# A change to a kernel

A Trainium2 kernel in Tile. Each change is traced through the code before it is run; then its result is given, and at the end why.

## The inputs

From the reference program:

~~~python
D_MODEL = 1024
BATCH = 1
SEQ = 1024
DEPTH = 2
GRID_W = 64
CTX_LEN = 256
NORM_EPS = 1e-6
F32 = jnp.float32
D_CONV = 512
D_RWKV = 512
RWKV_HEAD = 64
RWKV_HEADS = D_RWKV // RWKV_HEAD
RWKV_DECAY_RANK = 64
RWKV_ICLR_RANK = 64
RWKV_GATE_RANK = 128
RWKV_LN_EPS = 64e-5
D_NAT = 512
NAT_HEAD = 64
NAT_HEADS = D_NAT // NAT_HEAD
NAT_ROWS = 8
NAT_COLS = 16
GLA_HEADS = 4
GLA_DK = 64
GLA_DV = 128
D_GLA_K = GLA_HEADS * GLA_DK
D_GLA_V = GLA_HEADS * GLA_DV
GLA_GATE_RANK = 16
GLA_GATE_TEMP = 16.0
GLA_CHUNK = 64
ROPE_BASE = 10000.0
N_EXPERTS = 16
D_EXPERT = 1536
EC_CAPACITY_FACTOR = 2
EVEN_SPLIT = [D_CONV, D_CONV, D_CONV, D_RWKV, D_RWKV, D_RWKV, RWKV_DECAY_RANK, RWKV_ICLR_RANK, RWKV_GATE_RANK]
ODD_SPLIT = [D_NAT, D_NAT, D_NAT, D_GLA_K, D_GLA_K, D_GLA_V, D_GLA_V, GLA_GATE_RANK]
EVEN_IN = sum(EVEN_SPLIT)
ODD_IN = sum(ODD_SPLIT)
kernel_name = 'hybrid_diffusion_conv_rwkv7_natten_gla_ecmoe'
_first_inputs = setup_inputs
_narrow_inputs = setup_inputs
~~~

The reference program's inputs, by name, type and shape:

~~~text
x: float32 [1, 1024, 1024]
c: float32 [1, 1024]
ctx: float32 [1, 256, 1024]
c_ctx: float32 [1024]
ada_w: float32 [2, 1024, 6144]
ada_b: float32 [2, 6144]
norm1_g: float32 [2, 1024]
norm2_g: float32 [2, 1024]
ev_w_in: float32 [1, 1024, 3328]
ev_w_out: float32 [1, 1024, 1024]
conv_w: float32 [1, 3, 512]
rw_k_k: float32 [1, 512]
rw_k_a: float32 [1, 512]
rw_r_k: float32 [1, 8, 64]
rw_w0: float32 [1, 2, 512]
rw_w_up: float32 [1, 2, 64, 512]
rw_a0: float32 [1, 2, 512]
rw_a_up: float32 [1, 2, 64, 512]
rw_g_up: float32 [1, 128, 512]
rw_ln_g: float32 [1, 512]
rw_ln_b: float32 [1, 512]
od_w_in: float32 [1, 1024, 3088]
od_w_out: float32 [1, 1024, 1024]
nat_qn_g: float32 [1, 64]
nat_kn_g: float32 [1, 64]
nat_rpb: float32 [1, 8, 15, 31]
gla_a_up: float32 [1, 2, 16, 256]
gla_a_b: float32 [1, 2, 256]
gla_ln_g: float32 [1, 128]
moe_router: float32 [2, 1024, 16]
moe_w1: float32 [2, 16, 1024, 1536]
moe_w3: float32 [2, 16, 1024, 1536]
moe_w2: float32 [2, 16, 1536, 1024]
~~~

## The kernel

This version passes the check below. Parts that the changes do not touch are left out, as marked.

~~~python
from contextlib import ExitStack
from itertools import chain, islice, zip_longest
import numpy as np
import concourse.bass as bass
import concourse.tile as tile
from concourse import mybir
FT = mybir.dt.float32
I32 = mybir.dt.int32
U32 = mybir.dt.uint32
BF = mybir.dt.bfloat16
FR = mybir.dt.float32r
AF = mybir.ActivationFunctionType
OP = mybir.AluOpType
AX = mybir.AxisListType
PSUM = bass.MemoryType.PSUM
DRAM = bass.MemoryType.DRAM
D = 1024
LC, LL = 256, 1024
LT = LC + LL
NTT = LT // 128
NCH = LT // 64
# ... lines 22 to 27 left out
for _name, _w in (("conv", 12), ("kk", 4), ("ka", 4), ("rk", 4),
# ... lines 29 to 35 left out
                  ("mask0", 128), ("mask1", 128), ("scan", 512)):
    CC[_name] = _n
    _n += _w
NCC = _n
# ... lines 40 to 45 stand in the diff
    inv = (np.float32(10000.0) ** (-np.arange(16, dtype=np.float32) / np.float32(16))).astype(np.float32)
    pos = np.where((f // 32)[:, None] == 0, (t // 64)[None, :], (t % 64)[None, :]).astype(np.float32)
    ang = (pos * inv[f % 16][:, None]).astype(np.float32).astype(np.float64)
    return np.concatenate([np.cos(ang), np.sin(ang)], 1).astype(np.float32)
def gla_masks():
    j, i = np.arange(64)[:, None], np.arange(64)[None, :]
    out = np.zeros((2, 64, NLV, 64), np.float32)
    for d in range(2):
        for n, B in enumerate((32, 16, 8)):
            lo, hi = (j, i) if d == 0 else (i, j)
            out[d, :, n, :] = (lo // (2 * B) == hi // (2 * B)) & (lo % (2 * B) < B) & (hi % (2 * B) >= B)
        out[d, :, 3, :] = (i // 8 == j // 8) & ((j <= i) if d == 0 else (j >= i))
    return np.ascontiguousarray(out.reshape(2, 64, NLV * 64))
def nat_masks():
    out = np.zeros((8, 128, 384), np.float32)
    q, k = np.arange(128), np.arange(384)
    for R in range(2):
        for j in range(4):
            qr, qc = (8 * R + 7 - q // 16)[:, None], (16 * j + 15 - q % 16)[:, None]
            kr, kc = (KR[R] + k // 32)[None, :], (KB[j] + k % 32)[None, :]
            rs, cs = np.clip(qr - 4, 0, 8), np.clip(qc - 8, 0, 48)
            ok = (kr >= rs) & (kr < rs + 8) & (kc >= cs) & (kc < cs + 16)
            out[4 * R + j] = np.where(ok, 0.0, -1e30)
    return out
def rot_table():
    m = np.zeros((128, 128), np.float32)
    for f in range(128):
        lo = f % 32 < 16
        m[f + 16 if lo else f - 16, f] = -1.0 if lo else 1.0
    return m
def const_table():
# ... lines 77 to 90 left out
        o = CC[f"mask{d}"]
        c[:, o:o + 128] = np.where(np.arange(128)[None, :] < 64, ts < tt, ts <= tt)
    sc = np.ones(512, np.float32)
    sc[::64] = 0.0
# ... lines 95 to 114 stand in the diff
    def setup(self, es):
        nc, tc, I = self.nc, self.tc, self.I
        self.cp = cp = es.enter_context(tc.tile_pool(name="const", bufs=1))
        self.dp = es.enter_context(tc.tile_pool(name="dram", bufs=1, space=DRAM))
        self.pc = cp.tile([128, NPC], FT, name="pc")
        nc.sync.dma_start(self.pc, I["pcol"])
        self.cst = cp.tile([128, NCC], FT, name="cst")
# ... lines 122 to 124 left out
        self.eps = cp.tile([128, 4], FT, name="eps")
        for i, v in enumerate((EPS, 1e-12, 64e-5)):
            nc.vector.memset(self.eps[:, i:i + 1], v)
        sc = cp.tile([128, 8, 32], FT, name="silu")
        nc.vector.memset(sc, 0.0)
        for j, n in enumerate(("c", "cc")):
            nc.scalar.activation(sc[:, :, j], self.pcv(n, 8), AF.Silu)
        self.silu = sc
        self.modD = [self.dp.tile([6, 2, 2, 512], FT, name=f"mod{l}") for l in range(2)]
    def pcv(self, n, w, off=0):
        return self.pc[:, PC[n] + off:PC[n] + off + w]
    def ada(self, l, chunks, nk, wp, rp, pp):
        nc, I = self.nc, self.I
        row = lambda src, off: bass.AP(tensor=src.tensor, offset=src.offset + off, ap=[[0, 2], [1, 512]])
        for ch in chunks:
            kind, half = ch // 2, ch % 2
            ps = pp.tile([128, 512], FT, name="adaps")
            for k0 in range(0, 8, nk):
                w = wp.tile([128, nk, 512], FT, name="adaw")
                src = I["ada_w"][l, k0 * 128:(k0 + nk) * 128, ch * 512:(ch + 1) * 512]
                nc.sync.dma_start(w, src.rearrange("(k p) f -> p k f", p=128))
                for k in range(k0, k0 + nk):
                    g = k % 4
                    nc.tensor.matmul(ps[32 * g:32 * g + 32, :], self.silu[:, k, :], w[:, k - k0, :], start=k < 4,
                                     stop=k >= 4)
                if k0 + nk < 8:
                    yield
            rows = rp.tile([128, 512], FT, name="adarow")
            nc.scalar.activation(rows, ps, AF.Copy)
            b = rp.tile([2, 512], FT, name="adab")
            nc.sync.dma_start(b, row(I["ada_b"], l * 6 * D + ch * 512))
            pb = pp.tile([2, 512], FT, name="adaps")
            nc.tensor.matmul(pb, self.cst[:, CC["sel"]:CC["sel"] + 2], rows, start=True, stop=True)
            nc.vector.tensor_tensor(b, b, pb, OP.add)
            if kind in (1, 4):
                g = rp.tile([2, 512], FT, name="adag")
                nc.sync.dma_start(g, row(I["norm1_g" if kind == 1 else "norm2_g"], l * D + half * 512))
# ... lines 162 to 167 stand in the diff
        nc = self.nc
        ss = sp.tile([128, 2], FT, name="ss")
        nc.scalar.activation(xn, xt, AF.Square, accum_out=ss[:, 0:1])
        nc.scalar.activation(ss[:, 1:2], ss[:, 0:1], AF.Sqrt, bias=self.eps[:, 0:1], scale=1.0 / D)
# ... lines 172 to 174 left out
        nc.vector.tensor_tensor(xn, xn, B, OP.add)
    def split(self, src, hi, lo):
        self.nc.scalar.activation(hi, src, AF.Copy)
        self.nc.vector.tensor_tensor(lo, src, hi.bitcast(FT), OP.subtract)
    def mm3(self, ps, a, b, start, stop, **kw):
        for i, (x, y) in enumerate(((0, 0), (1, 0), (0, 1))):
            self.nc.tensor.matmul(ps, a[x], b[y], start=start and i == 0, stop=stop and i == 2, **kw)
    def transpose8(self, xn, pp):
        for k0 in range(0, 8, 4):
            pt = pp.tile([128, 4, 128], FT, name="tp")
            for k in range(k0, k0 + 4):
                self.nc.tensor.transpose(pt[:, k - k0, :], xn[:, k * 128:(k + 1) * 128], self.ident)
            yield slice(k0, k0 + 4), pt
    def hidden(self, l, lat_src, ctx_src, hT, rp, xp, sp, pp):
        nc = self.nc
        A, B = ([self.mod_row(rp, l, k, j) for j in range(2)] for k in (1, 0))
# ... lines 191 to 200 left out
    def proj_tile(self, hT, w, c, pp, blks=None):
        nc = self.nc
        for b0, bn in blks or self.BLK:
            ps = pp.tile([128, 512], FT, name="pj")
            for k in range(8):
                self.mm3(ps[:, :bn], [x[:, k, c * 128:(c + 1) * 128] for x in w], [h[:, k, b0:b0 + bn] for h in hT],
                         k == 0, k == 7)
            yield b0, bn, ps
    def load_w(self, wp, src, c0, n, name="wch"):
        w = wp.tile([128, 8, n], FT, name=name, bufs=1)
        self.nc.sync.dma_start(w, src[:, c0:c0 + n].rearrange("(k p) f -> p k f", p=128))
        hl = [wp.tile([128, 8, n], FR, name=name + x) for x in "hl"]
        self.split(w, *hl)
        return hl
    def project_rows(self, hT, w, n, dst, tp, pp):
        for t in range(NTT):
            ps = pp.tile([128, 512], FT, name="pj")
            for k in range(8):
                self.mm3(ps[:, :n], [h[:, k, t * 128:(t + 1) * 128] for h in hT], [x[:, k, :] for x in w], k == 0, k == 7)
            v = tp.tile([128, n], FT, name="v")
            self.nc.scalar.activation(v, ps[:, :n], AF.Copy)
            self.nc.sync.dma_start(dst[t * 128:(t + 1) * 128, :], v)
    def even_project(self):
        nc, tc, I = self.nc, self.tc, self.I
        W = I["ev_w_in"][0]
        dp = self.dp
        self.rD = dp.tile([NTT, 128, 512], FT, name="rD")
        self.kD = dp.tile([NTT, 128, 512], FT, name="kD")
        self.nkD = dp.tile([NTT, 128, 512], FT, name="nkD")
        self.vD = dp.tile([LT, 512], FT, name="vD")
        self.cvD = dp.tile([4, 128, LT], FT, name="cvD")
        self.bonD = dp.tile([128, NTT * 8], FT, name="bonD")
        with ExitStack() as es:
            P = lambda n, b, **k: es.enter_context(tc.tile_pool(name=n, bufs=b, **k))
            hp, wp = P("hT", 1), P("w", 2)
            pp = P("pp", 3, space=PSUM)
            p2 = P("pp2", 2, space=PSUM)
            hT = [hp.tile([128, 8, LT], FR, name="hT" + x) for x in "hl"]
            with ExitStack() as e2:
                P2 = lambda n, b, **k: e2.enter_context(tc.tile_pool(name=n, bufs=b, **k))
                rp, xp, sp, ap_ = P2("hr", 1), P2("hx", 2), P2("hs", 2), P2("hps", 2, space=PSUM)
# ... lines 242 to 249 stand in the diff
                    cb = col // 256 * 256
                    if cb not in w:
# ... lines 252 to 257 stand in the diff
                psb = p2.tile([128, NTT, 2, 8], FT, name="adaps")
                store = lambda d, f, src: nc.sync.dma_start(d[:, :, f * 128:(f + 1) * 128].rearrange("t p n -> p t n"),
                                                            src.rearrange("p (t n) -> p t n", n=128))
                def sums(i, f, s):
# ... lines 262 to 264 left out
                for f, wt, c in tiles(2048, 4):
                    for b0, bn, ps in self.proj_tile(hT, wt, c, pp):
                        nc.scalar.activation(k[:, f, b0:b0 + bn], ps[:, :bn], AF.Copy)
                    store(self.kD, f, k[:, f, :])
                    a = tp.tile([128, LT], FT, name="sqa")
                    nc.scalar.activation(a, k[:, f, :], AF.Square, scale=self.pcv("kk", 1, f))
                    sums(0, f, a)
                for f, wt, c in tiles(1536, 4):
                    r = tp.tile([128, LT], FT, name="r")
                    for b0, bn, ps in self.proj_tile(hT, wt, c, pp):
                        nc.scalar.activation(r[:, b0:b0 + bn], ps[:, :bn], AF.Copy)
                    store(self.rD, f, r)
                    a = tp.tile([128, LT], FT, name="sqa")
# ... lines 278 to 282 left out
                rs = rp.tile([128, NTT, 8], FT, name="rs")
                nc.vector.reciprocal(rs, sm[:, :, 0, :])
                rsT = rp.tile([8, LT], FT, name="rsT")
                for t in range(NTT):
                    pt = p2.tile([8, 128], FT, name="adaps")
                    nc.tensor.transpose(pt, rs[:, t, :], self.ident)
                    nc.vector.tensor_copy(rsT[:, t * 128:(t + 1) * 128], pt)
                for f in range(4):
                    nk = tp.tile([128, LT], FT, name="sqa")
                    for b0, bn in self.BLK:
                        ps = pp.tile([128, 512], FT, name="pj")
                        nc.tensor.matmul(ps[:, :bn], self.cst[0:8, CC["nselh"] + 128 * f:CC["nselh"] + 128 * f + 128],
                                         rsT[:, b0:b0 + bn], start=True, stop=True)
                        nc.vector.scalar_tensor_tensor(nk[:, b0:b0 + bn], k[:, f, b0:b0 + bn], self.pcv("kk", 1, f),
                                                       ps[:, :bn], op0=OP.mult, op1=OP.mult)
# ... lines 298 to 303 stand in the diff
                for b0, bn, ps in self.proj_tile(hT, wt, c, pp):
                    s = slice(b0, b0 + bn)
                    xw = tp.tile([128, 512], FT, name="xw")
                    if f == 0:
                        nc.scalar.activation(xw[0:64, :bn], ps[0:64, :bn], AF.Tanh)
                        nc.vector.tensor_copy(xw[64:128, :bn], ps[64:128, :bn])
                        nc.sync.dma_start(self.XWA[:, :, s].rearrange("a p n -> (a p) n"), xw[:, :bn])
# ... lines 311 to 336 stand in the diff
        self.yD = [dp.tile([LT, 512], FT, name=f"yD{d}") for d in range(2)]
        Ld = dp.tile([10, 64, 1024], FT, name="Ld")
        Gd = dp.tile([10, 4, 32, 16, 32], FT, name="Gd")
        es = ExitStack()
# ... lines 341 to 347 stand in the diff
            s1 = P("rws1", 1)
            pr = P("rwpr", 2, space=PSUM)
# ... lines 350 to 358 stand in the diff
                nc.sync.dma_start(wup[d][0:64, :], I["rw_w_up"][0, d])
# ... lines 360 to 369 stand in the diff
            TD = {}
            def prep(d, g):
                T = g if d == 0 else (1 - g if g < 2 else 11 - g)
                V = (lambda x: x) if d == 0 else (lambda x: x[:, :, ::-1])
                r3, k3, n3 = (ld.tile([128, 4, 128], FT, name=n) for n in ("lr", "lk", "ln"))
# ... lines 375 to 377 left out
                xwa = ld.tile([65, 2, 128], FT, name="lx")
                nc.gpsimd.memset(xwa[64:65], 1.0)
                nc.sync.dma_start(xwa[0:64], self.XWA[:, :, tok].rearrange("a p n -> p a n"))
                s = tm.tile([128, 4, 128], FT, name="s")
                a = tm.tile([128, 4, 128], FT, name="a")
                for dst, X, up in ((s, xwa[:, 0], wup), (a, xwa[:, 1], aup)):
                    ps = pr.tile([128, 4, 128], FT, name="pr")
                    for f in range(4):
                        nc.tensor.matmul(ps[:, f, :], up[d][:, f * 128:(f + 1) * 128], X, start=True, stop=True)
                    nc.scalar.activation(dst, V(ps) if dst is s else ps, AF.Sigmoid)
                    yield
                cs = tm.tile([128, 4, 128], FT, name="cs")
                fl = lambda x: x.rearrange("p f n -> p (f n)")
                nc.vector.tensor_tensor_scan(fl(cs), cc("scan", 512), fl(s), 0.0, OP.mult, OP.add)
                E = tm.tile([128, 4, 2, 65], FT, name="E")
# ... lines 393 to 402 stand in the diff
                enr = c4(en) if d == 0 else c4(en)[:, :, :, ::-1]
                nc.vector.tensor_tensor(AR[:, :, :, 64:128], nat(c4(r3)), Er, OP.mult)
                yield
                b1 = s
                nc.vector.tensor_tensor(b1, V(n3), V(a), OP.mult)
                nc.vector.tensor_tensor(BK[:, :, :, 0:64], c4(b1), c4(en), OP.mult)
                nc.vector.scalar_tensor_tensor(a, a, -1.0, ka[:, :, None].to_broadcast([128, 4, 128]),
                                               op0=OP.add, op1=OP.mult)
                nc.vector.scalar_tensor_tensor(a, a, 1.0, k3, op0=OP.add, op1=OP.mult)
                nc.vector.tensor_tensor(BK[:, :, :, 64:128], nat(c4(a)), enr, OP.mult)
                yield
                Dt = ch.tile([128, 4, 2], FT, name="Dt")
                nc.gpsimd.tensor_copy(Dt, E[:, :, :, 64])
                PB = ch.tile([128, 2, 8, 128], FT, name="PB")
                BT = ch.tile([128, 2, 8, 64], FT, name="BT")
                for c in range(2):
                    for hf in range(2):
                        ps = pr.tile([128, 4, 128], FT, name="pr")
                        rows = slice(64 * hf, 64 * hf + 64)
                        for p in range(4):
                            nc.tensor.matmul(ps[:, p, :], BK[rows, p, c, :], AR[rows, p, c, :], start=True, stop=True)
                        nc.vector.tensor_tensor(PB[:, c, hf::2, :], ps,
                                                mask[d][:, None, :].to_broadcast([128, 4, 128]), OP.mult)
                        yield
                    for b in range(2):
                        rs = slice(32 * b, 32 * b + 32)
                        o = 32 * b + 16 * d + 8 * c
                        dst = Ld[g, o:o + 8, :].rearrange("h (j i) -> j h i", j=32)
                        nc.sync.dma_start(dst, PB[rs, c, :, rs])
                    nc.gpsimd.tensor_tensor(BK[:, :, c], BK[:, :, c], Dt[:, :, c:c + 1].to_broadcast([128, 4, 128]),
                                            OP.mult)
                    ps = pr.tile([128, 4, 128], FT, name="pr")
                    for p in range(4):
                        nc.tensor.transpose(ps[:, p, :], BK[:, p, c, :], self.ident)
                    nc.scalar.activation(BT[:, c].rearrange("p h n -> p (h n)"), ps.rearrange("p f n -> p (f n)"), AF.Copy)
                    yield
                TD[d, g] = (AR, PB, BT, Dt)
            def inverse(g):
                Wt = wk.tile([128, 32, 32], FT, name="iW")
                for h in range(2):
                    nc.sync.dma_start(Wt[64 * h:64 * h + 64].rearrange("p a b -> p (a b)"), Ld[g])
                G = wk.tile([128, 16, 32], FT, name="iG")
# ... lines 445 to 447 left out
                tmp = wk.tile([128, 256], FT, name="itmp")
                for j in range(31):
                    n, m = 31 - j, j // 2 + 1
                    t3 = tmp[:, 0:m * n].rearrange("p (m i) -> p m i", i=n)
                    nc.vector.tensor_tensor(t3, Wt[:, j:j + 1, j + 1:].to_broadcast([128, m, n]),
                                            G[:, 0:m, j:j + 1].to_broadcast([128, m, n]), OP.mult)
                    nc.vector.tensor_tensor(G[:, 0:m, j + 1:], G[:, 0:m, j + 1:], t3, OP.subtract)
                    if j % 2:
                        yield
                for h in range(2):
                    dst = Gd[g].rearrange("q (m h) c i -> h q c m i", h=2)[h]
# ... lines 459 to 465 stand in the diff
                        nc.sync.dma_start(TT[r, :, r], Gd[g, 2 * b + d])
                    TD[d, g] += (TT,)
# ... lines 468 to 485 stand in the diff
                    nc.scalar.activation(TT[0:32, :, 32:64], z2, AF.Copy)
                    yield
            def serial(d, g, c):
# ... lines 489 to 498 stand in the diff
                XY = px.tile([128, 8, 64], FT, name="XY")
                for p in range(4):
# ... lines 501 to 511 stand in the diff
                for h in range(8):
                    nc.tensor.matmul(u[:, h, :], TT[:, 8 * c + h, :], X[:, h, :], start=True, stop=True)
                nc.scalar.activation(UV[0:64, 0:4], u[:, 0:4], AF.Copy)
                nc.vector.tensor_copy(UV[0:64, 4:8], u[:, 4:8])
                yield
                N = pu.tile([128, 512], FT, name="pu")
                nv = N.rearrange("p (f v) -> p f v", f=4)
                for p in range(4):
                    nc.tensor.matmul(nv[:, p, :], BT[:, c, 2 * p:2 * p + 2, :], UV[:, 2 * p:2 * p + 2, :],
# ... lines 521 to 549 stand in the diff
        self.nc.sync.dma_start(t, bass.AP(tensor=src.tensor, offset=src.offset + off, ap=[[0, 128], [1, n]]))
        return t
    def even_readout(self, T, mx, rp, sp, pp, C):
        nc = self.nc
        rows = slice(T * 128, (T + 1) * 128)
        y0, y1, v = (rp.tile([128, 512], FT, name=n) for n in ("y0", "y1", "vt"))
        for t, s in ((y0, self.yD[0]), (y1, self.yD[1]), (v, self.vD)):
# ... lines 557 to 559 left out
        nc.vector.tensor_tensor(y0, y0, y1, OP.add)
        m = sp.tile([128, 3, 8], FT, name="m")
        nc.vector.tensor_reduce(m[:, 0], h3(y0), axis=AX.X, op=OP.add)
        nc.vector.tensor_scalar(m[:, 1], m[:, 0], 1.0 / 64, None, op0=OP.mult)
        nc.vector.tensor_tensor(h3(y0), h3(y0), b3(m[:, 1]), OP.subtract)
        nc.scalar.activation(y1, y0, AF.Square)
        nc.vector.tensor_reduce(m[:, 0], h3(y1), axis=AX.X, op=OP.add)
# ... lines 567 to 571 left out
        nc.gpsimd.tensor_tensor(v, v, C["lnb"], OP.add)
        nc.vector.tensor_tensor(y0, y0, v, OP.add)
        ps = pp.tile([128, 512], FT, name="pa")
        xg = rp.tile([128, 128], FT, name="xg")
# ... lines 576 to 578 left out
        pt = pp.tile([128, 4, 128], FT, name="pa")
# ... lines 580 to 612 left out
        ps = pp.tile([128, NE], FT, name="pl")
# ... lines 614 to 652 left out
    def moe(self, l, parts, es):
        nc, tc, I = self.nc, self.tc, self.I
        P = lambda n, b, **k: es.enter_context(tc.tile_pool(name=n, bufs=b, **k))
        wp, whp = P("mw", 6), P("mwh", 3)
        xp, hp, sp = P("mx", 2), P("mh", 2), P("ms", 2)
# ... lines 658 to 683 left out
        def chunk(src, k0, nk, c):
            w = wp.tile([128, 4, 512], FT, name="w")
            nc.sync.dma_start(w, src[k0 * 128:(k0 + nk) * 128, c * 512:(c + 1) * 512].rearrange("(k p) f -> p k f", p=128))
            hi, lo = (whp.tile([128, 4, 512], FR, name=n) for n in ("wh", "wl"))
# ... lines 688 to 728 left out
        for e in range(NE):
# ... lines 730 to 732 left out
            hid.append(hp.tile([128, 12, 32], FT, name="hc") if two else None)
# ... lines 734 to 766 left out
    def layer0(self):
        nc, tc, I = self.nc, self.tc, self.I
        dp = self.dp
# ... lines 770 to 774 left out
        with tk as tkp:
            lg = tkp.tile([128, NTT, NE], FT, name="lg")
            with ExitStack() as es:
                self.rwp = es.enter_context(tc.tile_pool(name="rwp", bufs=1))
                self.even_project()
                self.even_scan()
                P = lambda n, b, **k: es.enter_context(tc.tile_pool(name=n, bufs=b, **k))
                c1 = P("ro1", 1)
                rp, xp, sp = P("rop", 2), P("rox", 2), P("ros", 2)
                pp = P("ropp", 2, space=PSUM)
                C = {"lng": self.bcast_row(c1, I["rw_ln_g"], 0, 512, "lng"),
                     "lnb": self.bcast_row(c1, I["rw_ln_b"], 0, 512, "lnb")}
                C["gup"] = c1.tile([128, 512], FT, name="gup")
                nc.sync.dma_start(C["gup"], I["rw_g_up"][0])
                C["bon"] = c1.tile([128, NTT * 8], FT, name="bon")
                nc.sync.dma_start(C["bon"], self.bonD)
                wo = self.load_out(c1, xp, I["ev_w_out"][0])
                rt = c1.tile([128, 8, NE], FT, name="rt")
                nc.sync.dma_start(rt, I["moe_router"][0].rearrange("(k p) e -> p k e", p=128))
                gt1, A2, B2 = ([self.mod_row(c1, 0, k, j) for j in range(2)] for k in (2, 4, 3))
                for T in range(NTT):
                    j = 1 if T < 2 else 0
                    mx = rp.tile([128, 8, 128], FT, name="mx")
                    nc.sync.dma_start(mx[:, 0:4, :], self.cvD[:, :, T * 128:(T + 1) * 128].rearrange("f p n -> p f n"))
                    self.even_readout(T, mx, rp, sp, pp, C)
# ... lines 800 to 802 left out
                    self.out_proj(gt1[j], [mx], wo, xt, xp, sp, pp)
                    self.route(A2[j], B2[j], xt, (self.cr if T < 2 else self.xr)[r0, :],
                               (self.cn if T < 2 else self.xn[0])[r0, :], lg[:, T, :], rt, xp, sp, pp)
            if self.stop == "mix0":
# ... lines 807 to 813 stand in the diff
                    nc.vector.tensor_copy(q, t)
                    setattr(self, n, q)
            with ExitStack() as es:
                self.moe(0, [(128, self.li, self.lgt, self.xn[0], 0, self.xr),
                             (32, self.ci, self.cg, self.cn, 1, self.cr)], es)
            self.dump("x0", self.xr)
            self.dump("ctx0", self.cr)
    def head_rms(self, src, n, ntt, pool, tp, p2, eps, name):
        nc = self.nc
        psb = p2.tile([128, ntt, 2 * n], FT, name="sums")
        for f in range(n):
            a = tp.tile([128, ntt * 128], FT, name="sqa", bufs=1)
# ... lines 826 to 829 left out
        return self.rms_rows(psb, 2 * n, ntt, pool, p2, eps, 64, name)
    def rms_rows(self, psb, n, ntt, pool, p2, eps, width, name, rname="rst"):
# ... lines 832 to 836 left out
        for t in range(ntt):
            pt = p2.tile([n, 128], FT, name=rname)
# ... lines 839 to 841 left out
    def odd_project(self, op):
        nc, tc, I, dp = self.nc, self.tc, self.I, self.dp
        W = I["od_w_in"][0]
# ... lines 845 to 855 left out
        with ExitStack() as es:
            P = lambda n, b, **k: es.enter_context(tc.tile_pool(name=n, bufs=b, **k))
            hp, wp = P("ohT", 1), P("ow", 2)
            hT = [hp.tile([128, 8, LT], FR, name="hT" + x) for x in "hl"]
            with tc.tile_pool(name="ohp", bufs=2, space=PSUM) as hps, tc.tile_pool(name="oxp", bufs=2) as xp, \
                    tc.tile_pool(name="osp", bufs=2) as sp, tc.tile_pool(name="ohr", bufs=1) as hr:
                self.hidden(1, self.xr, self.cr, hT, hr, xp, sp, hps)
            tp = P("otp", 2)
            pp = P("opp", 3, space=PSUM)
            p2 = P("opp2", 2, space=PSUM)
# ... lines 866 to 878 left out
            with tc.tile_pool(name="orp", bufs=1) as rp:
# ... lines 880 to 883 left out
                for dst, c0, sc in ((self.gq, 1536, 0.125), (self.gk, 1792, 1.0)):
                    o = dst.shape[2] - LL
                    for f in range(2):
                        wt, c = tile_of(c0 + f * 128)
                        for b0, bn, ps in self.proj_tile(hT, wt, c, pp, self.BLK if o else LAT):
# ... lines 889 to 894 left out
                            pr = pp.tile([128, 512], FT, name="pj")
# ... lines 896 to 904 left out
            for f in range(4):
                wt, c = tile_of(2560 + f * 128)
# ... lines 907 to 912 left out
            rp = P("onp", 1)
            for c0, g, sc, n in ((0, "qn", 0.125, LL), (512, "kn", 1.0, LT)):
# ... lines 915 to 917 left out
                for f in range(4):
                    wt, c = tile_of(c0 + f * 128)
# ... lines 920 to 924 left out
                for f in range(4):
                    for b0, bn in blks:
# ... lines 927 to 935 left out
                        R = (b0 - o) // 512
# ... lines 937 to 942 left out
    def gla(self, es):
        nc, tc, I = self.nc, self.tc, self.I
        P = lambda n, b, **k: es.enter_context(tc.tile_pool(name=n, bufs=b, **k))
        g1, tm, ch, st = P("g1", 1), P("gtm", 2), P("gch", 2), P("gst", 3)
        pz, po = P("gpz", 2, space=PSUM), P("gpo", 1, space=PSUM)
        O = self.go
# ... lines 949 to 957 left out
        F = [slice(64 * h, 64 * h + 64) for h in range(2)]
        T = F[::-1]
        G, SV = {}, {}
# ... lines 961 to 972 left out
        def prep(d, s):
# ... lines 974 to 1016 left out
            if s:
# ... lines 1018 to 1052 left out
                for c in (0, 2):
                    for h in range(2):
                        ps = pz.tile([128, 2, NLV, 64], FT, name="z")
                        for p in range(2):
                            for lv in range(NLV):
                                for i in range(2):
                                    cs = slice(64 * (c + i), 64 * (c + i) + 64)
# ... lines 1060 to 1069 left out
        def chunk(d, n):
# ... lines 1071 to 1079 left out
            if n < NCH - 1:
                for h in range(2):
                    src, dst = o[b - a - 64:b - a, 2 * h:2 * h + 2], SV[d, n + 1][F[h], h]
# ... lines 1083 to 1086 left out
            if n >= 4:
                m = (t0 - LC) // 64 + c
                dst = O[F[m % 2], m // 2]
# ... lines 1090 to 1121 left out
        def preps(s):
# ... lines 1123 to 1127 left out
        for s in range(-1, 5):
            jobs = [(n, f(q)) for n, f, q in ((4 if s < 3 else 8, chunks, s), (24, preps, s + 1)) if 0 <= q < 5]
            yield from beside(jobs)
    def nat(self, es):
        nc, tc, I = self.nc, self.tc, self.I
        P = lambda n, b, **k: es.enter_context(tc.tile_pool(name=n, bufs=b, **k))
        n1, bp, sp = P("n1", 1), P("nb", 2), P("ns", 2)
        pa = P("npa", 2, space=PSUM)
# ... lines 1136 to 1142 left out
        def pair(j, R, heads, nq, mb, PT, r8):
# ... lines 1144 to 1172 left out
            for i in range(2):
                tp = pt.tile([128, 4, 128], FT, name="pT")
# ... lines 1175 to 1181 left out
            tp = pt.tile([128, 4, 128], FT, name="pT")
# ... lines 1183 to 1186 left out
        for R in range(2):
            for j in range(4):
# ... lines 1189 to 1213 left out
                tp = pt.tile([128, 4, 128], FT, name="pT")
# ... lines 1215 to 1217 left out
                tp = pt.tile([128, 4, 128], FT, name="pT")
# ... lines 1219 to 1224 left out
                dst = self.no[:, :, 512 * R:512 * R + 512].rearrange("p f (r c) -> p f r c", c=64)
                for f in range(4):
                    nc.vector.scalar_tensor_tensor(dst[:, f, :, 16 * j:16 * j + 16], v(o)[:, f], -1.0, v(rb)[:, f],
                                                   op0=OP.mult, op1=OP.mult)
                yield
    def layer1(self):
        nc, tc, I, dp = self.nc, self.tc, self.I, self.dp
        P = lambda es, n, b, **k: es.enter_context(tc.tile_pool(name=n, bufs=b, **k))
        out = self.out[0]
        with tc.tile_pool(name="tk1", bufs=1) as tkp:
            lg = tkp.tile([128, 8, NE], FT, name="lg")
            with ExitStack() as e0:
# ... lines 1237 to 1240 left out
                with ExitStack() as es:
                    interleave([(200, 0.0, 1.0, self.gla(es)), (200, 0.0, 1.0, self.nat(es))])
                c1, xp, sp = P(e0, "f1", 1), P(e0, "fx", 2), P(e0, "fs", 2)
                pp = P(e0, "fpp", 2, space=PSUM)
                wo = self.load_out(c1, xp, I["od_w_out"][0])
                rt = c1.tile([128, 8, NE], FT, name="rt")
                nc.sync.dma_start(rt, I["moe_router"][1].rearrange("(k p) e -> p k e", p=128))
                gt1, A2, B2 = (self.mod_row(c1, 1, k, 0) for k in (2, 4, 3))
                for t in range(8):
                    r = slice(t * 128, (t + 1) * 128)
                    xt = xp.tile([128, D], FT, name="xt")
                    nc.sync.dma_start(xt, self.xr[r, :])
                    self.out_proj(gt1, [self.no[:, :, r], self.go[:, t]], wo, xt, xp, sp, pp)
                    self.route(A2, B2, xt, out[r, :], self.xn[1][r, :], lg[:, t, :], rt, xp, sp, pp)
# ... lines 1255 to 1261 stand in the diff
                nc.vector.tensor_copy(q[1], lgt)
            with ExitStack() as es:
                self.moe(1, [(128, q[0], q[1], self.xn[1], 0, out)], es)
    stop = None
    def run(self):
        with ExitStack() as es:
            self.setup(es)
# ... lines 1269 to 1271 left out
_INS = ['x', 'c', 'ctx', 'c_ctx', 'ada_w', 'ada_b', 'norm1_g', 'norm2_g', 'ev_w_in', 'ev_w_out', 'conv_w', 'rw_k_k',
# ... lines 1273 to 1305 left out
~~~

## The check

Each version is built for the chip and then run in the instruction-level simulator with its race detector on. The run must end, and the outputs must be finite and agree with the reference within bounds. A version can fail by a data race, a semaphore race, a deadlock, NaN or inf, wrong values, a read of memory that it has not written, or a refusal by the build. The simulator fills memory that was never written with NaN and refuses most reads of bytes that still belong to an earlier tile. Tile gives a tile its slot at its first write; tiles of one tag take their slots in the order in which the code first writes them, while other ready work may be reordered; a deadlock over slots is found when the kernel is built.

## Change 1, to the kernel above

~~~diff
--- before.py
+++ after.py
@@ -40,6 +40,7 @@
 KB = (0, 8, 24, 32)
 KR = (0, 4)
 NLV = 4
+PS = PI = PM = PP = 0
 def rope_tables():
     f = np.arange(128) % 64
     t = np.arange(LL)
@@ -95,20 +96,32 @@
     c[:, CC["scan"]:CC["scan"] + 512] = sc
     return c
 def interleave(jobs):
-    for _ in beside([(n / (b - a), g, a) for n, a, b, g in jobs]):
+    for _ in beside([(n / (b - a), g, a, *r) for n, a, b, g, *r in jobs]):
         pass
 def beside(jobs):
-    jobs = [[j[2] if len(j) > 2 else 0.0, 1.0 / j[0], j[1]] for j in jobs]
+    jobs = [[j[2] if len(j) > 2 else 0.0, 1.0 / j[0], j[1], j[3] if len(j) > 3 else 0] for j in jobs]
     while jobs:
         j = min(jobs, key=lambda x: x[0])
         try:
-            yield next(j[2])
+            if j[3] and TC:
+                with TC[0].high_priority(offset=j[3]):
+                    x = next(j[2])
+                yield x
+            else:
+                yield next(j[2])
             j[0] += j[1]
         except StopIteration:
             jobs.remove(j)
+class Pools:
+    def __init__(self, tc):
+        self.tc = tc
+        TC[:] = [tc]
+    def tile_pool(self, **k):
+        return self.tc.tile_pool(**k) if k.get("space") == DRAM else self.tc.tile_pool(reuse_waits="tile", **k)
+TC = []
 class Kern:
     def __init__(self, nc, tc, I, out, dbg=None):
-        self.nc, self.tc, self.I, self.out, self.dbg = nc, tc, I, out, dbg or {}
+        self.nc, self.tc, self.I, self.out, self.dbg = nc, Pools(tc), I, out, dbg or {}
     def dump(self, name, ap):
         if name in self.dbg:
             self.nc.sync.dma_start(self.dbg[name], ap)
@@ -162,6 +175,9 @@
                 nc.vector.scalar_tensor_tensor(b, b, 1.0, g, op0=OP.add, op1=OP.mult)
             nc.sync.dma_start(self.modD[l][kind, :, half, :], b)
             yield
+    def adas(self, wp, rp, pp, part):
+        for l, a, b in ((0, 4, 12), (1, 0, 4)) if part == 0 else ((1, 4, 12),):
+            yield from self.ada(l, range(a, b), 2, wp, rp, pp)
     def mod_row(self, pool, l, kind, j):
         return self.bcast_row(pool, self.modD[l], (2 * kind + j) * D, D, f"mod{kind}{j}")
     def norm_rows(self, xt, xn, A, B, sp):
@@ -242,8 +258,13 @@
                 for _ in self.ada(0, range(4), 4, P2("haw", 2), rp, p2):
                     pass
                 self.hidden(0, I["x"][0], I["ctx"][0], hT, rp, xp, sp, ap_)
+            self.hTD = [dp.tile([LT // 256, 128, 8, 256], FR, name="hTD" + x) for x in "hl"]
+            for b in range(LT // 256):
+                for i in range(2):
+                    nc.gpsimd.dma_start(self.hTD[i][b], hT[i][:, :, b * 256:(b + 1) * 256])
             tp = P("tp", 2)
             w = {}
+            adas = self.adas(P("haw2", 3), tp, p2, 0)
             def tiles(c0, n):
                 for f in range(n):
                     col = c0 + f * 128
@@ -252,6 +273,8 @@
                         w.clear()
                         w[cb] = self.load_w(wp, W, cb, 256)
                     yield f, w[cb], (col - cb) // 128
+                    for _ in islice(adas, 4):
+                        pass
             with tc.tile_pool(name="rk", bufs=1) as rp:
                 k = rp.tile([128, 4, LT], FT, name="k")
                 sm = rp.tile([128, NTT, 2, 8], FT, name="sm")
@@ -298,6 +321,8 @@
                     store(self.nkD, f, nk)
             for cb in (2560, 2816):
                 self.project_rows(hT, self.load_w(wp, W, cb, 256), 256, self.vD[:, cb - 2560:cb - 2304], tp, pp)
+                for _ in islice(adas, 8):
+                    pass
             self.XWA = dp.tile([2, 64, LT], FT, name="XWA")
             self.XG = dp.tile([128, LT], FT, name="XG")
             for f, wt, c in tiles(3072, 2):
@@ -311,26 +336,50 @@
                     else:
                         nc.scalar.activation(xw[:, :bn], ps[:, :bn], AF.Sigmoid)
                         nc.sync.dma_start(self.XG[:, s], xw[:, :bn])
-            cp = es.enter_context(tc.tile_pool(name="cv", bufs=2))
+            for _ in adas:
+                pass
+    def conv(self, P):
+        nc = self.nc
+        W = self.I["ev_w_in"][0]
+        hp, wp, cp, c1, pp = P("cvh", 1), P("cvw", 2), P("cvt", 2), P("cv1", 1), P("cvp", 1, space=PSUM)
+        keep = c1.tile([128, 4, 3], FT, name="keep")
+        for b in range(LT // 256):
+            h = [hp.tile([128, 8, 256], FR, name="cvh" + x) for x in "hl"]
+            for i in range(2):
+                nc.gpsimd.dma_start(h[i], self.hTD[i][b])
+            if b < 2:
+                nc.gpsimd.memset(keep, 0.0)
             for f in range(4):
-                t3 = []
-                for i in range(3):
-                    dst = cp.tile([128, LT], FT, name=f"cv{i}")
-                    for _, wt, c in tiles(512 * i + 128 * f, 1):
-                        for b0, bn, ps in self.proj_tile(hT, wt, c, pp):
-                            nc.scalar.activation(dst[:, b0:b0 + bn], ps[:, :bn], AF.Copy)
-                    t3.append(dst)
-                u, gb, gc = t3
-                nc.vector.tensor_tensor(gc, gc, u, OP.mult)
+                u = cp.tile([128, 259], FT, name="cvu", bufs=1)
+                g = cp.tile([128, 257], FT, name="cvg", bufs=1)
+                t = cp.tile([128, 257], FT, name="cvx")
+                nc.gpsimd.tensor_copy(u[:, 0:2], keep[:, f, 0:2])
+                nc.gpsimd.tensor_copy(g[:, 0:1], keep[:, f, 2:3])
+                nc.gpsimd.memset(u[:, 258:259], 0.0)
+                for i, dst in enumerate((u[:, 2:258], g[:, 1:257], t[:, 0:256])):
+                    col = 512 * i + 128 * f
+                    ps = pp.tile([128, 256], FT, name="cvp")
+                    for k0 in (0, 4):
+                        w = wp.tile([128, 4, 128], FT, name="cvw")
+                        nc.sync.dma_start(w, W[k0 * 128:k0 * 128 + 512, col:col + 128].rearrange("(k p) f -> p k f", p=128))
+                        hi, lo = (wp.tile([128, 4, 128], FR, name="cvw" + x) for x in "hl")
+                        nc.scalar.activation(hi, w, AF.Copy)
+                        nc.gpsimd.tensor_tensor(lo, w, hi.bitcast(FT), OP.subtract)
+                        for k in range(4):
+                            self.mm3(ps, (hi[:, k], lo[:, k]), (h[0][:, k0 + k], h[1][:, k0 + k]), k0 + k == 0, k0 + k == 7)
+                            if k % 2:
+                                yield
+                    nc.scalar.activation(dst, ps, AF.Copy)
+                nc.gpsimd.tensor_tensor(u[:, 2:258], u[:, 2:258], t[:, 0:256], OP.mult)
                 cw = lambda i: self.pcv("conv", 1, 4 * i + f)
-                nc.vector.tensor_scalar(u, gc, cw(1), None, op0=OP.mult)
-                for a, b in ((0, LC), (LC, LT)):
-                    nc.vector.scalar_tensor_tensor(u[:, a + 1:b], gc[:, a:b - 1], cw(0), u[:, a + 1:b],
-                                                   op0=OP.mult, op1=OP.add)
-                    nc.vector.scalar_tensor_tensor(u[:, a:b - 1], gc[:, a + 1:b], cw(2), u[:, a:b - 1],
-                                                   op0=OP.mult, op1=OP.add)
-                nc.vector.tensor_tensor(u, u, gb, OP.mult)
-                nc.sync.dma_start(self.cvD[f], u)
+                nc.vector.tensor_scalar(t, u[:, 0:257], cw(0), None, op0=OP.mult)
+                for i in (1, 2):
+                    nc.vector.scalar_tensor_tensor(t, u[:, i:i + 257], cw(i), t, op0=OP.mult, op1=OP.add)
+                nc.gpsimd.tensor_tensor(t, t, g, OP.mult)
+                x, y = (1 if b < 2 else 0), (257 if b in (0, LT // 256 - 1) else 256)
+                nc.sync.dma_start(self.cvD[f, :, 256 * b - 1 + x:256 * b - 1 + y], t[:, x:y])
+                nc.gpsimd.tensor_copy(keep[:, f, 0:2], u[:, 256:258])
+                nc.gpsimd.tensor_copy(keep[:, f, 2:3], g[:, 256:257])
     def even_scan(self):
         nc, tc, I = self.nc, self.tc, self.I
         dp = self.dp
@@ -341,7 +390,7 @@
         with es:
             P = lambda n, b, **k: es.enter_context(tc.tile_pool(name=n, bufs=b, **k))
             wk = P("rw1", 1)
-            ld = P("rwl", 1)
+            ld = P("rwl", 2)
             tm = P("rwt", 2)
             ch = P("rwc", 5)
             st = P("rws", 2)
@@ -350,9 +399,7 @@
             px = P("rwpx", 2, space=PSUM)
             pu = P("rwpu", 2, space=PSUM)
             py = P("rwpy", 1, space=PSUM)
-            pa = P("rwpa", 1, space=PSUM)
-            aw = P("rwaw", 3)
-            adas = chain(self.ada(0, range(4, 12), 2, aw, s1, pa), self.ada(1, range(12), 2, aw, s1, pa))
+            conv = self.conv(P)
             wup = [wk.tile([65, 512], FT, name=f"wup{d}") for d in range(2)]
             aup = [wk.tile([65, 512], FT, name=f"aup{d}") for d in range(2)]
             for d in range(2):
@@ -360,10 +407,9 @@
                 nc.sync.dma_start(wup[d][64:65, :], I["rw_w0"][0, d:d + 1])
                 nc.sync.dma_start(aup[d][0:64, :], I["rw_a_up"][0, d])
                 nc.sync.dma_start(aup[d][64:65, :], I["rw_a0"][0, d:d + 1])
-            St = [[wk.tile([128, 4, 128], FT, name=f"St{d}{i}") for i in range(2)] for d in range(2)]
+            St = [wk.tile([128, 4, 128], FT, name=f"St{d}") for d in range(2)]
             for d in range(2):
-                for i in range(2):
-                    nc.gpsimd.memset(St[d][i], 0.0)
+                nc.gpsimd.memset(St[d], 0.0)
             cc = lambda n, w: self.cst[:, CC[n]:CC[n] + w]
             mask = [cc(f"mask{d}", 128) for d in range(2)]
             ka = self.pcv("ka", 4)
@@ -393,10 +439,10 @@
                 nc.gpsimd.memset(E[:, :, :, 0:1], 1.0)
                 c4 = lambda x: x.rearrange("p f (c n) -> p f c n", c=2)
                 nc.scalar.activation(E[:, :, :, 1:65], c4(cs), AF.Exp, scale=-C0)
-                en = tm.tile([128, 4, 128], FT, name="en")
+                en = cs
                 nc.scalar.activation(en, cs, AF.Exp, scale=C0)
                 AR = ch.tile([128, 4, 2, 128], FT, name="AR")
-                BK = s1.tile([128, 4, 2, 128], FT, name="BK")
+                BK = s1.tile([128, 4, 2, 128], FT, name="BK", bufs=2)
                 nc.vector.tensor_tensor(AR[:, :, :, 0:64], c4(V(n3)), E[:, :, :, 0:64], OP.mult)
                 nat = (lambda x: x) if d == 0 else (lambda x: x[:, :, ::-1, :])
                 Er = E[:, :, :, 1:65] if d == 0 else E[:, :, :, 64:0:-1]
@@ -459,7 +505,8 @@
                     for q in range(4):
                         nc.sync.dma_start(dst[q], G[64 * h + 16 * q:64 * h + 16 * q + 16])
                 for d in range(2):
-                    TT = ch.tile([64, 16, 64], FT, name="TT", bufs=4)
+                    TT = ch.tile([128, 16, 64], FT, name="TT", bufs=4)
+                    nc.gpsimd.memset(TT[64:128], 0.0)
                     nc.gpsimd.memset(TT[32:64, :, 0:32], 0.0)
                     for b in range(2):
                         r = slice(32 * b, 32 * b + 32)
@@ -468,18 +515,18 @@
             def merge(g):
                 for d in range(2):
                     AR, PB, BT, Dt, TT = TD[d, g]
-                    TS = s1.tile([32, 16, 32], FT, name="TS")
+                    Z = s1.tile([64, 16, 32], FT, name="Z")
+                    TS = Z[0:32]
                     nc.vector.transpose(TS, TT[0:32, :, 0:32])
-                    ps = pr.tile([128, 4, 128], FT, name="pr")
+                    ps = px.tile([128, 8, 64], FT, name="XY")
                     z = ps[32:64].rearrange("p a b -> p (a b)").rearrange("p (c n) -> p c n", n=32)
                     for c in range(2):
                         for h in range(8):
                             nc.tensor.matmul(z[:, 8 * c + h, :], PB[0:32, c, h, 32:64], TS[:, 8 * c + h, :],
                                              start=True, stop=True)
-                    Z = s1.tile([64, 16, 32], FT, name="Z")
                     nc.scalar.activation(Z[32:64], z, AF.Copy)
                     yield
-                    ps = pr.tile([128, 4, 128], FT, name="pr")
+                    ps = px.tile([128, 8, 64], FT, name="XY")
                     z2 = ps[0:32].rearrange("p a b -> p (a b)").rearrange("p (c n) -> p c n", n=32)
                     for c in range(16):
                         nc.tensor.matmul(z2[:, c, :], Z[32:64, c, :], TT[32:64, c, 32:64], start=True, stop=True)
@@ -489,10 +536,11 @@
                 AR, PB, BT, Dt, TT = TD[d, g]
                 n = 2 * g + c
                 nat = n if d == 0 else (3 - n if n < 4 else 23 - n)
-                S, Sn = St[d][n % 2], St[d][1 - n % 2]
+                S = St[d]
                 UV = st.tile([128, 8, 64], FT, name="UV")
                 dr = lambda X: bass.AP(tensor=X.tensor, offset=X.offset + nat * 64 * 512,
                                        ap=[[512, 64], [1, 512]])
+                nc.gpsimd.memset(UV[0:64], 0.0)
                 nc.sync.dma_start(UV[64:128].rearrange("p h v -> p (h v)"), dr(self.vD))
                 SD = st.tile([128, 4, 128], FT, name="SD")
                 nc.gpsimd.tensor_tensor(SD, S, Dt[:, :, c:c + 1].to_broadcast([128, 4, 128]), OP.mult)
@@ -501,11 +549,11 @@
                     nc.tensor.matmul(XY[:, 2 * p:2 * p + 2, :], AR[:, p, c, :], S[:, p, :], start=p == 0, stop=False,
                                      skip_group_check=True)
                 for h in range(8):
-                    nc.tensor.matmul(XY[0:64, h, :], PB[64:128, c, h, 0:64], UV[64:128, h, :], start=False, stop=True,
+                    nc.tensor.matmul(XY[0:64, h, :], PB[:, c, h, 0:64], UV[:, h, :], start=False, stop=True,
                                      skip_group_check=True)
-                X = st.tile([64, 8, 64], FT, name="X")
-                nc.scalar.activation(X[:, 0:4], XY[0:64, 0:4], AF.Copy)
-                nc.vector.tensor_copy(X[:, 4:8], XY[0:64, 4:8])
+                X = st.tile([128, 8, 64], FT, name="X")
+                nc.scalar.activation(X[:, 0:4], XY[:, 0:4], AF.Copy)
+                nc.vector.tensor_copy(X[:, 4:8], XY[:, 4:8])
                 yield
                 U = pu.tile([128, 512], FT, name="pu")
                 u = U[0:64].rearrange("p (h v) -> p h v", h=8)
@@ -521,29 +569,27 @@
                                      start=True, stop=True)
                 for i in range(2):
                     q = slice(64 * i, 64 * i + 64)
-                    nc.vector.tensor_tensor(Sn[q, :, q], nv[q, :, q], SD[q, :, q], OP.add)
-                y = py.tile([64, 8, 64], FT, name="y1")
+                    nc.vector.tensor_tensor(S[q, :, q], nv[q, :, q], SD[q, :, q], OP.add)
+                y = py.tile([128, 8, 64], FT, name="y1")
                 for h in range(8):
-                    nc.tensor.matmul(y[:, h, :], PB[:, c, h, 64:128], UV[:, h, :], start=True, stop=True)
-                Y = st.tile([64, 8, 64], FT, name="Y")
-                nc.scalar.activation(Y, XY[64:128], AF.Copy)
-                nc.vector.tensor_tensor(Y, Y, y, OP.add)
-                nc.sync.dma_start(dr(self.yD[d]), Y.rearrange("p h v -> p (h v)"))
+                    nc.tensor.matmul(y[64:128, h, :], PB[:, c, h, 64:128], UV[:, h, :], start=True, stop=True)
+                nc.vector.tensor_tensor(X[64:128], X[64:128], y[64:128], OP.add)
+                nc.sync.dma_start(dr(self.yD[d]), X[64:128].rearrange("p h v -> p (h v)"))
             NG = 10
             def serials(g):
                 for c in range(2):
                     for _ in zip_longest(*(serial(d, g, c) for d in range(2))):
                         yield
             def preps(g):
-                for d in range(2):
-                    yield from prep(d, g)
+                for _ in zip_longest(*(prep(d, g) for d in range(2))):
+                    yield
             for g in range(-2, NG):
-                jobs = [(n, a, b, f(q)) for n, a, b, f, q in
-                        ((6, 0.0, 1.0, serials, g), (15, 0.2, 0.7, inverse, g + 1), (6, 0.9, 1.0, merge, g + 1),
-                         (20, 0.1, 0.9, preps, g + 2)) if 0 <= q < NG]
-                jobs.append((8, 0.0, 1.0, islice(adas, 8)))
+                jobs = [(n, a, b, f(q), o) for n, a, b, f, q, o in
+                        ((6, 0.0, 1.0, serials, g, 0), (15, 0.2, 0.7, inverse, g + 1, 0), (6, 0.9, 1.0, merge, g + 1, 0),
+                         (10, 0.1, 0.9, preps, g + 2, 0)) if 0 <= q < NG]
+                jobs.append((24, 0.0, 1.0, islice(conv, 24)))
                 interleave(jobs)
-            for _ in adas:
+            for _ in conv:
                 pass
     def bcast_row(self, pool, src, off, n, name):
         t = pool.tile([128, n], FT, name=name)
@@ -807,7 +853,12 @@
                 self.dump("xm0", self.xr)
                 self.dump("ctxm0", self.cr)
                 return
-            with tc.tile_pool(name="tkw", bufs=1) as tw, tc.tile_pool(name="tkps", bufs=2, space=PSUM) as pp:
+            with tc.tile_pool(name="tkw", bufs=1, side="right") as tw, tc.tile_pool(name="tkps", bufs=1, space=PSUM, side="right") as pp:
+                with tc.tile_pool(name="taw", bufs=3, side="right") as aw, \
+                        tc.tile_pool(name="tar", bufs=2, side="right") as ar, \
+                        tc.tile_pool(name="tap", bufs=1, space=PSUM, side="right") as ap_:
+                    for _ in self.adas(aw, ar, ap_, 1):
+                        pass
                 (ci, cg), (li, lgt) = self.topk(lg, [(0, 2, 32), (2, 8, 128)], tw, pp)
                 for n, t in (("li", li), ("lgt", lgt), ("ci", ci), ("cg", cg)):
                     q = tkp.tile(list(t.shape), t.dtype, name="k" + n)
@@ -1255,7 +1306,7 @@
             self.dump("xm1", out)
             if self.stop == "mix1":
                 return
-            with tc.tile_pool(name="tkw1", bufs=1) as tw, tc.tile_pool(name="tkps1", bufs=2, space=PSUM) as pp:
+            with tc.tile_pool(name="tkw1", bufs=1, side="right") as tw, tc.tile_pool(name="tkps1", bufs=1, space=PSUM, side="right") as pp:
                 (li, lgt), = self.topk(lg, [(0, 8, 128)], tw, pp)
                 q = [tkp.tile(list(t.shape), t.dtype, name=n) for n, t in (("li1", li), ("lg1", lgt))]
                 nc.vector.tensor_copy(q[0], li)
~~~

### Trace

1. The diff, hunk by hunk.
- Constants `PS = PI = PM = PP = 0`, unused in the printed lines.
- `interleave`/`beside`: optional priority field. `Pools` adds `reuse_waits="tile"` to every pool outside DRAM.
- `adas(wp, rp, pp, part)`: generator over `ada` chunks, tags `adaw`, `adarow`, `adab`, `adag`, `adaps`.
- `even_project`: `hT` copied to DRAM `hTD` (float32r) from GpSimd; pool `haw2`; `adas` runs on `tp` and `p2`.
- `tiles`: four `adas` steps after each yield; eight after each `project_rows`; any rest drained at the end.
- `conv`: new generator, pools `cvh`, `cvw`, `cvt`, `cv1`, PSUM `cvp`; writes `cvD`.
- `even_scan`: `rwl` bufs 2, `rwpa` and `rwaw` removed, `St` one tile per direction, `en = cs`, `BK` bufs 2, `TT` 128 partitions.
- `merge`: `TS = Z[0:32]`, PSUM from `px` tag `XY`.
- `serial`: memset of `UV[0:64]`, K=128 matmuls, `X` 128 partitions, state updated in place, `y` at partitions 64:128.
- Scheduling: `preps` zipped, `conv` interleaved.
- `layer0`, `layer1`: pools `side="right"`, `tkps` bufs 1, `adas` part 1.

2. Priority field. Every job in the new list carries `o = 0` and the `conv` job has none, so `j[3]` is 0 and `high_priority` is never called. `self.tc` is now `Pools`, which has only `tile_pool`; the printed lines use nothing else of it. What `side="right"` does, the Trainium skill does not say.

3. Slots of tag `adaps`. `p2 = P("pp2", 2, space=PSUM)` gives this tag two slots. Question: how many `adaps` tiles are live once `adas` shares `p2` with `psb = p2.tile([128, NTT, 2, 8], FT, name="adaps")`?
- The body of `sums` is left out. The call `sums(0, f, a)` stands in the loop over `tiles(2048, 4)`, and `psb` with its axis of 2 is named by no printed line after its allocation; `sm` has the same shape and is read only after both loops, `nc.vector.reciprocal(rs, sm[:, :, 0, :])`. This reads as `psb` collecting column f on each trip and being copied after the loops.
- Trip f=0: the body runs first, so `psb` is written and takes slot A. The generator then resumes at `for _ in islice(adas, 4)`.
- `ada(0, range(4, 12), 2, ...)`, chunk 4: `ps = pp.tile([128, 512], FT, name="adaps")`, first written at k0=0, takes slot B. Yields follow k0=0, 2, 4 (`k0 + nk < 8`); the fourth step does k0=6 and the tail, so four steps are one whole chunk.
- Tail: `rows` copied from `ps`, then `pb = pp.tile([2, 512], FT, name="adaps")`. Its matmul reads `rows`, and the copy into `rows` is the last reader of `ps`. Slot B is released after that copy, and `pb` takes it. `nc.vector.tensor_tensor(b, b, pb, OP.add)` frees it.
- Trip f=1: chunk 5, `ps` takes B after that add. One slot serves the chain `ps`, `pb`, `ps`, and none of them depends on the release of `psb`.
No cycle forms here. Later `pt` tiles of the same tag come after both loops, between chunks.

4. PSUM in `even_project`: `pp` 3 banks, `pp2` 2, nothing new. In `even_scan`: `pr` 2, `px` 2, `pu` 2, `py` 1, `cvp` 1, total 8, with `rwpa` gone. `y` grows in partitions only: 512 fp32, one bank.

5. Slots of tag `XY`, two in `px`, now wanted by `merge` too. `serial` yields after the `X` copies and after the `UV` copies, which gives three steps per c and six per g. Earlier `XY[64:128]` was read in the third step; now `X[:, 0:4]` and `X[:, 4:8]` read all of `XY` in the first step, and no later line names it. Each `merge` tile is written and copied out before its yield. Every `XY` tile is thus finished within the step that writes it, and two slots suffice.

6. `preps` zipped: d=0 and d=1 are alive together. `ld` has bufs 2, `tm` 2, `BK` `bufs=2`, matching two directions; `en = cs` removes a tag. `en` is written in place after the `E` activation reads `cs`, both ScalarE, ordered by Tile's tracking of the tile. Tags `AR`, `PB`, `BT`, `Dt` have 5 slots. In round g, groups g (serial) and g+1 hold four; prep(g+2) wants two more, now both at once.
- `AR` for (0, g+2) takes the fifth slot. `AR` for (1, g+2) needs the release of `AR` (0, g), last read in the first step of serial c=1.
- That serial step needs `St`, `UV`, `SD`, `XY`, `X`; `XY` tiles of that round before it come only from serial c=0, as merge starts at 0.9. None depends on prep(g+2).
- `PB` (1, g+2) waits for the third step of serial c=1 while holding a `pr` slot; serial uses no `pr` and merge has left it. The wait resolves.

7. SBUF in `even_scan`, per partition. `ch`: `AR` 4 KiB×5, `PB` 8×5, `BT` 4×5, `TT` 4×4 = 96, plus `Dt`. `wk`: `wup`/`aup` 8, `St` 4, `iW` 4, `iG` 2, `itmp` 1 = 19. `ld`: (6+1)×2 = 14. `tm`: (6+2.03)×2 = 16.1. `st`: `UV`, `SD`, `X` 2×2 each = 12. `s1`: `BK` 8, `Z` 2 = 10. `conv`: `cvh` 16, `cvw` 12, `cvt` about 4.1, total 32.2. Sum about 199.5 KiB before the constants. `silu` 1 KiB; `cst` has at least 768 columns, 3 KiB; `lg` 640 B; `pc` and the rest of `cst` are left out. Known total about 204.2 against the roughly 208 KiB usable in the Trainium skill, page "SBUF — State Buffer". Removed: `rwaw` 12, ada rows 6, `St` 4, `en` 4, `Y` 4, `TS` 2 = 32; added 32.2+7+4 = 43. The byte sum cannot be completed; the margin is under 4 KiB.

8. `even_project` SBUF: `hT` 80, `w` 8+32 = 40, `haw2` 12, `tp` (`sqa` 10, `r` 10, `v` 2, `xw` 4, ada rows 12) 38, `rk` 20+5+1 = 26: 196 plus constants. `cv` (30) is gone. It fits with more room.

9. `conv` indices. `u[:, 2+j]` is token 256b+j, so `t[:, i]` is the output for token 256b−1+i with taps u[i], u[i+1], u[i+2]; `g[:, i]` is the same token. b=0: x=1, y=257, tokens 0..255, last tap `u[:, 258]` = 0. b=1: `keep` zeroed, tokens 256..510. b=2: 511..766. b=4: 1023..1279. All of `cvD` is written once. Steps: 5×4×3×2×2 = 240 of 288 offered. The `hTD` DMAs have equal dtypes and run from GpSimd. `lo` is a float32r output on GpSimd, new for that engine; the Trainium skill does not say whether it is legal.

10. `serial` values. `UV[0:64]` is zero, so `PB[0:64]` adds nothing to `XY[0:64]`. `TT[64:128]` is zero and `X[64:128]` finite, so `u` is unchanged. `S` is read by `SD` and the `XY` matmuls before the in-place add; off-diagonal blocks stay zero. `X[64:128]` and `y[64:128]` share partitions. In `merge`, `TS` is partitions 0:32 and the copy writes `Z[32:64]`, disjoint. Matmuls into `z2` and `z` use separate tiles, though different row tiles.

11. `modD`: layer 0 chunks 4..11 are written in `even_project`, before the readout; layer 1 chunks 0..3 there, 4..11 before `topk`. Twelve chunks need 48 steps, all taken by the `islice(adas, 4)` and `islice(adas, 8)` calls. `topk` is left out, so bufs 1 for `tkps` cannot be checked.

12. No printed line gives a certain fault. Open risks, in build order: the GpSimd float32r write, the SBUF total of step 7, one slot in `tkps`. The riskiest new access is `pb` beside the held `psb`, closed by `nc.scalar.activation(rows, ps, AF.Copy)` releasing slot B. A pass is forecast, with a refusal by the build the nearest alternative.

Verdict before the run: it passes the check (chance of passing: 50 in 100).

### Result

The version passed the check.

## Why change 1 passed

A near version deadlocked:

~~~text
DeadlockException: Deadlock detected!
Tile lx_2471 (needed by I-2472, InstMemset from kernel.py::425) is waiting for a slot of tag 'lx' (without tag= or offset=, a tile's tag is its name) of pool 'rwl' (bufs=1); all of that tag's slots are held by lx_2454.
Tile iG_3147 (needed by I-3148, InstMemset from kernel.py::491) is waiting for a slot of tag 'iG' (without tag= or offset=, a tile's tag is its name) of pool 'rw1' (bufs=1); all of that tag's slots are held by iG_2619.
[cut]
~~~

From that version to this one (the hunks that bear on the fault; 11 others are left out):

~~~diff
--- before.py
+++ after.py
@@ -390,6 +391,6 @@
             P = lambda n, b, **k: es.enter_context(tc.tile_pool(name=n, bufs=b, **k))
             wk = P("rw1", 1)
-            ld = P("rwl", 1)
-            tm = P("rwt", 1)
+            ld = P("rwl", 2)
+            tm = P("rwt", 2)
             ch = P("rwc", 5)
             st = P("rws", 2)
~~~

The tightest place is `preps`, which now runs both directions in step through `zip_longest`. The line that keeps it right is `ld = P("rwl", 2)`.

The rule comes from the check, not from a skill page: a tile gets its slot at its first write, and tiles of one tag are first written in code order. The `pr` tiles therefore go `s` of d=0, `s` of d=1, `a` of d=0. The matmuls for `s` of d=1 read that direction's `xwa`, tag `lx`. With one slot, `nc.gpsimd.memset(xwa[64:65], 1.0)` of d=1 waits for the `xwa` of d=0. Its last readers are the matmuls on `xwa[:, 1]`, whose `pr` tile must follow the blocked one. That is a cycle.

The message fits: `lx_2471`, needed by an InstMemset, waits in pool `rwl` (bufs=1) on `lx_2454`. These are likely d=1 and d=0 of one group. The `iG_3147` wait is likely downstream, since `inverse` needs what `prep` writes to `Ld`. With two slots each direction holds its own `xwa`.

`ld = P("rwl", 1)` also stood in the earlier passing kernel. There `yield from prep(d, g)` finished d=0 before d=1 began.

The same hunk raises `tm` to 2. The printed message names no `rwt` tag; `ld` at 2 with `tm` at 1 is not run.

The trace in hindsight. Step 6 decided it: "`ld` has bufs 2 ... matching two directions". It closed on the count without tracing the `pr` order, and step 12 named `pb`, not `lx`, as the riskiest access.

Step 5 is false in "six per g": `serial` has two yields, so `serials` yields twice per c and four times per g; the third part runs with the next step. Its finding on `XY` stands.

The pass settles that the build accepts the SBUF total, the float32r `lo` on GpSimd and one slot in `tkps`; the chip is not run. Step 3 rested on the left-out `sums`, step 7 on `pc` and `cst`, step 11 on `topk`.

To carry over. When two generators that ran one after the other are zipped, list each tag held across a `yield` and check that it has a slot per live generator. For a tag with one slot, test whether its last reader writes a tile of another tag that the code orders behind the blocked generator's tile.
